# A change to a kernel

A Trainium2 kernel in Tile for eight cores. Each change is traced through the code before it is run; then its result is given, and at the end why.

## The inputs

From the reference program:

~~~python
D_MODEL = 1024
BATCH = 1
SEQ = 256
DEPTH = 2
N_BRANCHES = 4
BRANCH_WIDTH = D_MODEL // N_BRANCHES
MOBA_HEADS = 4
MOBA_HEAD_DIM = BRANCH_WIDTH // MOBA_HEADS
MOBA_BLOCK = 256
MOBA_TOPK = 3
Q_BLOCK = 128
CONV_WIDTH = 3
POOL_WINDOWS = (2, 4, 8, 16)
POOL_GROUP = BRANCH_WIDTH // len(POOL_WINDOWS)
DIFF_HEADS = 4
DIFF_V_DIM = BRANCH_WIDTH // DIFF_HEADS
DIFF_QK_DIM = DIFF_V_DIM // 2
REL_BUCKETS = 32
REL_MAX_DIST = 128
N_ATTN_HEADS = MOBA_HEADS + DIFF_HEADS
N_MIX_SLICES = 10
W_IN_WIDTH = N_MIX_SLICES * BRANCH_WIDTH + N_BRANCHES * D_MODEL
D_FF_DENSE = 2816
N_EXPERTS = 8
TOP_K_EXPERTS = 2
D_FF_EXPERT = 3584
N_DENSE = (DEPTH + 1) // 2
N_MOE = DEPTH // 2
RMS_EPS = 1e-6
SUBLN_EPS = 1e-5
NEG_INF = -1e30
kernel_name = "hybrid_moba_conv_pool_diffattn_moe"
_drawn_inputs = setup_float32
def setup_float32(seed: int = 0) -> dict:
    key = jax.random.key(0)
    ks = jax.random.split(key, 20)
    def nrm(k, shape, scale):
        return jax.random.normal(k, shape, jnp.float32) * scale
    return {
        "x": nrm(ks[0], (BATCH, SEQ, D_MODEL), 1.0),
        "bias_table": nrm(ks[1], (REL_BUCKETS, N_ATTN_HEADS), 0.5),
        "mix_norm_g": 1.0 + nrm(ks[2], (DEPTH, D_MODEL), 0.05),
        "w_in": nrm(ks[3], (DEPTH, D_MODEL, W_IN_WIDTH), D_MODEL ** -0.5),
        "conv_w": nrm(ks[4], (DEPTH, CONV_WIDTH, BRANCH_WIDTH), CONV_WIDTH ** -0.5),
        "pool_w": nrm(ks[5], (DEPTH, len(POOL_WINDOWS), POOL_GROUP, POOL_GROUP), POOL_GROUP ** -0.5),
        "pool_scale": 1.0 + nrm(ks[6], (DEPTH, BRANCH_WIDTH), 0.1),
        "diff_lambda": nrm(ks[7], (DEPTH, 4, DIFF_QK_DIM), 0.1),
        "diff_subln_g": 1.0 + nrm(ks[8], (DEPTH, DIFF_V_DIM), 0.05),
        "branch_proj": nrm(ks[9], (DEPTH, N_BRANCHES, BRANCH_WIDTH, D_MODEL), BRANCH_WIDTH ** -0.5),
        "w_out": nrm(ks[10], (DEPTH, D_MODEL, D_MODEL), D_MODEL ** -0.5),
        "ffn_norm_g": 1.0 + nrm(ks[11], (DEPTH, D_MODEL), 0.05),
        "dense_w1": nrm(ks[12], (N_DENSE, D_MODEL, D_FF_DENSE), D_MODEL ** -0.5),
        "dense_w3": nrm(ks[13], (N_DENSE, D_MODEL, D_FF_DENSE), D_MODEL ** -0.5),
        "dense_w2": nrm(ks[14], (N_DENSE, D_FF_DENSE, D_MODEL), D_FF_DENSE ** -0.5),
        "moe_router": nrm(ks[15], (N_MOE, D_MODEL, N_EXPERTS), D_MODEL ** -0.5),
        "moe_w1": nrm(ks[16], (N_MOE, N_EXPERTS, D_MODEL, D_FF_EXPERT), D_MODEL ** -0.5),
        "moe_w3": nrm(ks[17], (N_MOE, N_EXPERTS, D_MODEL, D_FF_EXPERT), D_MODEL ** -0.5),
        "moe_w2": nrm(ks[18], (N_MOE, N_EXPERTS, D_FF_EXPERT, D_MODEL), D_FF_EXPERT ** -0.5),
        "final_norm_g": 1.0 + nrm(ks[19], (D_MODEL,), 0.05),
    }
def setup_float32(seed=0):
    import zlib
    import numpy as np
    out = dict(_drawn_inputs(seed))
    spreads = {}
    factors = {}
    for name, (base, spread) in spreads.items():
        noise = np.random.default_rng([zlib.crc32(name.encode()), seed]).standard_normal(out[name].shape)
        drawn = base * np.exp(spread * noise) if base else spread * noise
        out[name] = __import__('jax').numpy.asarray(drawn.astype(out[name].dtype))
    for name, factor in factors.items():
        out[name] = (out[name] * factor).astype(out[name].dtype)
    return out
def setup_inputs():
    return {k: jnp.asarray(v).astype(jnp.bfloat16) for k, v in setup_float32(0).items()}
~~~

## The kernel

This version passes the check below. Parts that the changes do not touch are left out, as marked.

~~~python
import math
import numpy as np
import concourse.bass as bass
from concourse import mybir
AX = ("core_a", "core_b", "hbm")
BF = mybir.dt.bfloat16
HF = mybir.dt.float16
F32 = mybir.dt.float32
FR = mybir.dt.float32r
ACT = mybir.ActivationFunctionType
ALU = mybir.AluOpType
X = mybir.AxisListType.X
# ... lines 13 to 15 left out
EPS = 1e-6
SUBLN_EPS = 1e-5
# ... lines 18 to 42 left out
def _tables():
# ... lines 44 to 55 left out
    cst = np.zeros((8, 128, 16), np.float32)
# ... lines 57 to 79 left out
def kernel(tc, ins, outs):
    import ml_dtypes
    nc = tc.nc
    V, S, T, G, SY = nc.vector, nc.scalar, nc.tensor, nc.gpsimd, nc.sync
# ... lines 84 to 92 left out
    KB = 1024
    W0 = 112 * KB
    with tc.sbuf_pool(name="wp", bufs=1) as wp, tc.sbuf_pool(name="cp", bufs=1) as cp, \
# ... lines 96 to 98 left out
        def ps(shape, dtype=F32):
            cnt[0] += 1
            n = 1
            for q in shape[1:]:
                n *= q
            t = pp.tile([128, 2048 // mybir.dt.size(dtype)], dtype, tag="ps", name=f"ps{cnt[0]}")
            v = t[0:shape[0], 0:n]
            if len(shape) == 3:
                v = v.rearrange("p (a b) -> p a b", a=shape[1])
            return v
        def tmp(shape, dtype, tag, pool=None):
            cnt[0] += 1
            return (pool or ap).tile(shape, dtype, tag=tag, name=f"{tag}_{cnt[0]}")
# ... lines 112 to 127 left out
        early, mix, ffn, moe, setup = (region(p) for p in ("early", "mix", "ffn", "moe", "setup"))
        def after(dma, inst):
            tc.add_manual_dep(dma.ins, inst.ins.name, mybir.DependencyInfo(mybir.DependencyClass.Sync, mybir.DependencyReason.DATA), reason="pace")
# ... lines 131 to 135 left out
        S.dma_start(out=c128[:], in_=c128_d[:, :].rearrange("p (a b) -> p a b", a=3))
        ident, tri, flipm = (c128[:, j, :] for j in range(3))
        prm = early([32, 128], BF, "prm")
        V.memset(prm[:], 0.0)
        S.dma_start(out=prm[0:8, :], in_=ins["mix_norm_g"][0].rearrange("(k p) -> k p", p=128))
        ohs = early([33, 512], BF, "ohs")
        G.dma_start(out=ohs[:], in_=oh_d[:, :])
        tcol = early([33, 1], BF, "tcol")
        V.memset(tcol[32:33, :], NEG)
        G.dma_start(out=tcol[0:32, :], in_=ins["bias_table"][:, :])
        prm2 = setup([32, 128], BF, "prm2")
        V.memset(prm2[:], 0.0)
        G.dma_start(out=prm2[1:3, :], in_=ins["ffn_norm_g"][:, :])
        G.dma_start(out=prm2[3:4, :], in_=ins["final_norm_g"][:].rearrange("(a p) -> a p", a=1))
        G.dma_start(out=prm2[4:10, 64:96], in_=ins["conv_w"][:, :, :].rearrange("l i c -> (l i) c"))
        G.dma_start(out=prm2[10:12, 96:128], in_=ins["pool_scale"][:, :])
        G.dma_start(out=prm2[12:14, 0:64], in_=ins["diff_subln_g"][:, :])
        dl = setup([128, 2, 4, 32], BF, "dl")
        G.dma_start(out=dl[:], in_=ins["diff_lambda"][:, :, :].rearrange("l a d -> (l a d)").partition_broadcast(128))
        identh = cp.tile([128, 128], HF, name="identh")
# ... lines 156 to 158 left out
        onesb = cp.tile([128, 128], BF, name="onesb")
# ... lines 160 to 162 left out
        mhalf = cp.tile([128, 2], F32, name="mhalf")
# ... lines 164 to 166 left out
        W = {}
        def w_tile(name, shape, off):
            W[name] = wp.tile(shape, BF, name=name, offset=off)
            return W[name]
        gate_on = [None]
        def ld(out, in_):
            d = SY.dma_start(out=out, in_=in_)
            if gate_on[0] is not None:
                after(d, gate_on[0])
# ... lines 176 to 181 left out
        def load_qkv(l):
            w = ins["w_in"][l].rearrange("(k p) n -> p k n", p=128)
            base = (pid % 4) * 64 + (pid // 4) * 1792
            for j in range(3):
                ld(W[f"wqk{l}"][:, :, 64 * j:64 * j + 64] if j < 2 else W[f"wvp{l}"][:, :, 0:64], w[:, :, bass.ds(base + 256 * j, 64)])
            ld(W[f"wvp{l}"][:, :, 64:128], w[:, :, bass.ds((pid // 2) * 64 + 1536, 64)])
        def load_cv(l):
            w = ins["w_in"][l].rearrange("(k p) n -> p k n", p=128)
            for j in range(3):
                ld(W[f"wcv{l}"][:, :, 32 * j:32 * j + 32], w[:, :, bass.ds(pid * 32 + 768 + 256 * j, 32)])
            ld(W[f"pw{l}"][0:64, :], ins["pool_w"][l, 0])
        def load_g(l, bs):
            w = ins["w_in"][l].rearrange("(k p) n -> p k n", p=128)
            for b in bs:
                ld(W[f"wg{l}"][:, b, :, :], w[:, :, bass.ds(pid * 128 + 2560 + 1024 * b, 128)])
        def load_po(l):
            bp, pj = ins["branch_proj"][l], W[f"pj{l}"]
            for b, p0, h0, nr, nh in ((0, 0, 0, 4, 4), (3, 64, 0, 4, 4), (1, 0, 4, 8, 2), (2, 0, 6, 8, 2)):
                ld(pj[p0:p0 + 16 * nr, h0:h0 + nh, :], bp[b].rearrange("(q h) n -> q h n", h=nh))
            ld(W[f"wo{l}"][:], ins["w_out"][l].rearrange("(p k) n -> p k n", p=128))
        off = mix_tiles(0, W0)
        for nm, shape, n in (("d1", [128, 8, 352], 5632), ("d3", [128, 8, 352], 5632), ("d2", [128, 3, 1024], 6144)):
            w_tile(nm, shape, off)
            off += n
        mix_tiles(1, off)
        cst = cp.tile([128, 16], F32, name="cst")
        xo_b = setup([128, 2, 128], BF, "xo_b")
        PM = wp.tile([128, 2, 256], BF, name="PM", offset=W0 + 55 * KB)
        def first_small():
            SY.dma_start(out=cst[:], in_=cst_d[bass.ds(pid, 1), :, :].rearrange("a p n -> (a p) n"))
            SY.dma_start(out=PM[:], in_=pm_d[bass.ds(pid, 1), :, :].rearrange("a p (i t) -> (a p) i t", i=2))
            SY.dma_start(out=prm2[0:1, :], in_=ins["mix_norm_g"][1:2, bass.ds(pid * 128, 128)])
            SY.dma_start(out=xo_b[:], in_=xv[:, :, bass.ds(pid * 128, 128)])
# ... lines 215 to 226 stand in the diff
        s2 = ins["moe_w2"][0, 0].rearrange("(f p) n -> p f n", p=128)
        def half(which, q, h):
            lst, src, o = ((mw1, s1, 0), (mw2, s2, W0), (mw3, s3, 56 * KB))[which - 1]
            if lst[q] is None:
                shape = [128, 4, 1024] if which == 2 else [128, 8, 512]
                lst[q] = wp.tile(shape, BF, name=f"mw{which}_{q}", offset=o + 8 * KB * q)
            if which == 2:
                ld(lst[q][:, 2 * h:2 * h + 2, :], src[:, 4 * q + 2 * h:4 * q + 2 * h + 2, :])
            else:
                ld(lst[q][:, 4 * h:4 * h + 4, :], src[:, 4 * h:4 * h + 4, 512 * q:512 * q + 512])
        order = [(w, q, h) for q in range(7) for w in (1, 3) for h in range(2)] + [(2, q, h) for q in range(7) for h in range(2)]
        def moe_next(n):
            for _ in range(n):
# ... lines 240 to 245 stand in the diff
                T.matmul(pd, lhsT=identh[:], rhs=src, start=True, stop=True)
        order_guard = tc.manual_schedule(engines={mybir.EngineType.PE, mybir.EngineType.DVE, mybir.EngineType.Activation})
        order_guard.__enter__()
        ss = cp.tile([128, 2], F32, name="ss0")
        junk = early([128, 1024], BF, "junk")
# ... lines 251 to 263 stand in the diff
        V.tensor_copy(brow[:], pb)
        BT = wp.tile([128, 2, 256], BF, name="BT", offset=W0 + 54 * KB)
        bw = brow[0:1, :]
# ... lines 267 to 286 stand in the diff
            return R
        GM1, GF0, GF1, GFIN, CW, PSC, SLN = 0, 1, 2, 3, 4, 10, 12
        par = cp.tile([128, 32], F32, name="par")
        rt = cp.tile([128, 8], F32, name="rt")
        cdg = cp.tile([128, 2, 3, 32], HF, name="cdg")
        gsub = cp.tile([128, 2], F32, name="gsub")
        ls = cp.tile([128, 4], F32, name="ls")
        le = cp.tile([128, 4], F32, name="le")
        neglam = cp.tile([128, 2], F32, name="neglam")
        lamv = cp.tile([128, 2, 2], F32, name="lamv")
        V.memset(lamv[:], 1.0)
        xT = cp.tile([128, 256], F32, name="xT")
        xgo = cp.tile([128, 256], F32, name="xgo")
        gh = cp.tile([128, 4], F32, name="gh")
        lp = setup([128, 4, 32], F32, "lp")
        G.tensor_tensor(lp[:].rearrange("p (l a) d -> p l a d", l=2), dl[:, :, 0::2, :], dl[:, :, 1::2, :], op=ALU.mult)
        def params():
            pt = ps([128, 32], BF)
            T.transpose(pt, prm2[:], ident[0:32, 0:32])
            V.tensor_copy(par[:], pt)
            V.tensor_reduce(ls[:], lp[:], axis=X, op=ALU.add)
            S.activation(le[:], ls[:], ACT.Exp)
            for l in range(2):
                V.tensor_tensor(neglam[:, l:l + 1], le[:, 2 * l + 1:2 * l + 2], le[:, 2 * l:2 * l + 1], op=ALU.subtract)
                V.tensor_scalar(lamv[:, l, 1:2], neglam[:, l:l + 1], -lam_init[l], cst[:, 2:3], op0=ALU.add, op1=ALU.mult)
            for l in range(2):
                V.tensor_scalar(gsub[:, l:l + 1], par[:, SLN + l:SLN + l + 1], cst[:, 5 + l:6 + l], cst[:, 7:8], op0=ALU.mult, op1=ALU.add)
            for j in range(6):
                G.tensor_scalar(cdg[64:96, j // 3, j % 3, :], identh[64:96, 64:96], par[64:96, CW + j:CW + j + 1], None, op0=ALU.mult)
        def params2():
            V.tensor_scalar(gh[:], par[:, 0:4], 0.5, None, op0=ALU.mult)
            px = ps([128, 256], BF)
            for i in range(2):
                T.transpose(px[:, 128 * i:128 * i + 128], xo_b[:, i, :], ident)
            S.copy(out=xT[:], in_=px)
            G.tensor_scalar(xgo[:], xT[:], par[:, GF0:GF0 + 1], None, op0=ALU.mult)
            G.tensor_copy(rt[:], rt_b[:])
        def gather(src, pat="R p f -> S p R f", **kw):
            dst = tmp([128, 8, 256], HF, "gath", gp)
            how = "rearrange" if "p S f" in pat.split("->")[0] else "repeat"
            with tc.collective(replica_groups=RG, shared_outs=[dst[:]], sems=1) as cc:
                inc = cc.remote_dma_broadcast_einops(dst[:], src, remote_sem=cc.sems[0], **{how: pat}, **kw)
                cc.wait_inc(cc.sems[0], inc, acquire=[dst[:]])
            return dst
        def residual(psrc):
            V.scalar_tensor_tensor(xT[:], in0=psrc, scalar=0.5, in1=xT[:], op0=ALU.mult, op1=ALU.add)
        def scaled(out, psrc, gcol):
            return V.scalar_tensor_tensor(out, in0=psrc, scalar=gh[:, gcol:gcol + 1], in1=xgo[:], op0=ALU.mult, op1=ALU.add)
        def prescale(gcol):
            V.tensor_scalar(xgo[:], xT[:], par[:, gcol:gcol + 1], None, op0=ALU.mult)
        def norm_hop(psrc, gcol, gnext):
            xg = tmp([128, 256], HF, "xg")
            scaled(xg[:], psrc, gcol)
            residual(psrc)
            sq = tmp([128, 256], BF, "sq")
            S.activation(sq[:], xT[:], ACT.Square, scale=1.0 / 32)
            pr = ps([128, 2])
            for i in range(2):
                T.matmul(pr[:, i:i + 1], lhsT=sq[:, 128 * i:128 * i + 128], rhs=onesb[:, 0:1], start=True, stop=True)
            warm_pe(xg[:], 10)
            row = tmp([128, 2], F32, "row")
# ... lines 348 to 358 stand in the diff
                i1 = cc.remote_dma_broadcast_einops(xgT[:], xg[:], remote_sem=cc.sems[0], repeat="R p f -> S p R f")
                i2 = cc.remote_dma_broadcast_einops(rows[:], row[:], remote_sem=cc.sems[1], repeat="R p f -> S p R f")
                cc.wait_inc(cc.sems[0], i1, acquire=[xgT[:]])
                cc.wait_inc(cc.sems[1], i2, acquire=[rows[:]])
            prescale(gnext)
            rsum = tmp([128, 2], F32, "rsum")
            V.tensor_reduce(rsum[:], rows[:].rearrange("p r f -> p f r"), axis=X, op=ALU.add)
            rtok = tmp([128, 2], F32, "rtok")
            G.tensor_tensor(rtok[:], rsum[:], mhalf[:], op=ALU.pow)
            return xgT, rtok
        def mixer(l, XG, R, rtok):
            wqk, wvp, wcv, wg, pj, wo, pw = (W[f"{n}{l}"] for n in ("wqk", "wvp", "wcv", "wg", "pj", "wo", "pw"))
# ... lines 371 to 387 stand in the diff
                    T.matmul(sc[i][:, m, :], lhsT=flipm, rhs=BT[:, i, 0:128 * (i + 1)], start=True, stop=False)
                    T.matmul(sc[i][:, m, :], lhsT=Q[:, m, 128 * i:128 * i + 128], rhs=K[:, 0:128 * (i + 1)], start=False, stop=True)
            nm = [mix([128, 2], F32, f"nm{i}") for i in range(2)]
            sm = [mix([128, 2], F32, f"sm{i}") for i in range(2)]
            E = [mix([128, 2, 128], HF, "E0"), mix([128, 2, 256], HF, "E1")]
            for i in (1, 0):
# ... lines 394 to 401 stand in the diff
                    T.matmul(pv[:, i, :], lhsT=XG[:, k, 128 * i:128 * i + 128], rhs=wvp[:, k, :], start=k == 0, stop=k == 7)
# ... lines 403 to 435 stand in the diff
                        T.matmul(pa[1][:, kt, :] if i else pa[0], lhsT=E[i][:, m, 128 * kt:128 * kt + 128], rhs=dm[i][:, m, :], start=m == 0, stop=m == 1)
                if i:
# ... lines 438 to 469 stand in the diff
                V.tensor_scalar(dn[:, i, :], identh[:], rr[:, i:i + 1], None, op0=ALU.mult)
# ... lines 471 to 482 stand in the diff
                incs = [cc.remote_dma_broadcast_einops(Y[:, h0:h1, :], mine[p0:p1, :], remote_sem=sem, repeat="R (p h) f -> S (R p) h f", sizes={"h": nh})
# ... lines 484 to 512 stand in the diff
                T.matmul(pw_, lhsT=wo[:, k, :], rhs=MG[:, k, :], start=k == 0, stop=k == 7)
            return pw_
        def scatter_evac(parts, snd, add=False):
            for h in range(4):
                d = snd[:, 2 * h:2 * h + 2, :]
                if add:
                    r = V.tensor_tensor(d, parts[h], d, op=ALU.add)
                elif h % 2:
                    r = V.tensor_copy(d, parts[h])
                else:
                    r = S.copy(out=d, in_=parts[h])
            return r
        def reduce_hop(snd):
            RV = gather(snd[:], pat="R p S f -> S p R f")
            pr = ps([128, 256])
            for k in range(8):
                T.matmul(pr, lhsT=identh[:], rhs=RV[:, k, :], start=k == 0, stop=k == 7)
            return pr
        XG, rtok = norm_hop(mixer(0, XG, None, rtok), GF0, GM1)
        gT = ffn([128, 3, 256], HF, "gT")
        R = None
        for j in range(3):
            M = 128 if j < 2 else 96
# ... lines 536 to 564 stand in the diff
        residual(pr)
        scaled(xg[:], pr, GF1)
        sqf = moe([128, 256], BF, "sqf")
        S.activation(sqf[:], xT[:], ACT.Square, scale=1.0 / 32)
        xgb = tmp([128, 256], HF, "xg")
        V.tensor_copy(xgb[:], xg[:])
        pt = ps([128, 256], HF)
        pl = ps([128, 2, 16])
        for i in range(2):
            T.matmul(pl[:, i, 0:8], lhsT=xg[:, 128 * i:128 * i + 128], rhs=rt[:], start=True, stop=True)
            T.matmul(pl[:, i, 8:9], lhsT=sqf[:, 128 * i:128 * i + 128], rhs=onesb[:, 0:1], start=True, stop=True)
        for i in range(2):
            T.transpose(pt[:, 128 * i:128 * i + 128], xgb[:, 128 * i:128 * i + 128], identh[:])
        lg = tmp([128, 2, 9], F32, "lg")
        V.tensor_copy(lg[:], pl[:, :, 0:9])
        prescale(GFIN)
        tm = tmp([128, 256], HF, "xg")
        at(S.copy(out=tm[:], in_=pt))
        moe_next(len(order))
        XT = tmp([128, 8, 256], HF, "gath", gp)
        LG = cp.tile([128, 8, 18], F32, name="LG")
        with tc.collective(replica_groups=RG, shared_outs=[XT[:], LG[:]], sems=2) as cc:
            i2 = cc.remote_dma_broadcast_einops(LG[:], lg[:].rearrange("p a b -> p (a b)"), remote_sem=cc.sems[1], repeat="R p f -> S p R f")
            i1 = cc.remote_dma_broadcast_einops(XT[:], tm[:], remote_sem=cc.sems[0], repeat="R p f -> S p R f")
            cc.wait_inc(cc.sems[1], i2, acquire=[LG[:]])
            cc.wait_inc(cc.sems[0], i1, acquire=[XT[:]])
        lgs = cp.tile([128, 2, 9], F32, name="lgs")
        V.tensor_reduce(lgs[:].rearrange("p a b -> p (a b)"), LG[:].rearrange("p r f -> p f r"), axis=X, op=ALU.add)
        rm = cp.tile([128, 2], F32, name="rm")
        V.tensor_scalar(rm[:], lgs[:, :, 8], EPS, None, op0=ALU.add)
        G.tensor_tensor(rm[:], rm[:], mhalf[:], op=ALU.pow)
        m8 = cp.tile([128, 2, 8], F32, name="m8")
# ... lines 597 to 615 stand in the diff
        def sel_tile(c0, n, scal, tag):
            t = tmp([128, 2, n], HF, tag)
            p = pos
            if c0:
                p = tmp([128, 2], F32, tag + "p")
                V.tensor_scalar(p[:], pos[:], -float(c0), None, op0=ALU.add)
            for i in range(2):
                V.tensor_scalar(t[:, i, :], iota[:, 0:n], p[:, i:i + 1], scal[:, i:i + 1], op0=ALU.is_equal, op1=ALU.mult)
            return t
        sel0 = sel_tile(0, CAP, rm, "sel")
        V.tensor_copy(ntok[:], ppos[0:1, 2:3])
        dd = cp.tile([128, 2], F32, name="dd")
        V.tensor_tensor(dd[:], m8[:, :, 1], m8[:, :, 0], op=ALU.subtract)
        V.tensor_tensor(dd[:], dd[:], rm[:], op=ALU.mult)
        ee = cp.tile([128, 2], F32, name="ee")
        S.activation(ee[:], dd[:], ACT.Exp)
        w12 = cp.tile([128, 2, 2], F32, name="w12")
        V.tensor_scalar(w12[:, :, 0], ee[:], 1.0, None, op0=ALU.add)
        V.reciprocal(w12[:, :, 0], w12[:, :, 0])
        V.tensor_tensor(w12[:, :, 1], w12[:, :, 0], ee[:], op=ALU.mult)
        V.tensor_tensor(eq[:], eq[:], w12[:], op=ALU.mult)
        gate = cp.tile([128, 2], F32, name="gate")
        V.tensor_reduce(gate[:], eq[:], axis=X, op=ALU.add)
        def expert_pass(c0, C, sel):
            nf = 512 // C
            HG = mo.tile([128, 8, C], HF, name=f"HG{c0}", offset=8512)
            for h in range(0, 8, nf):
                kk = min(nf, 8 - h)
                ph = ps([128, nf, C])
                for k in range(kk):
                    for i in range(2):
                        T.matmul(ph[:, k, :], lhsT=XT[:, h + k, 128 * i:128 * i + 128], rhs=sel[:, i, :], start=i == 0, stop=i == 1)
                if (h // nf) % 2:
# ... lines 649 to 664 stand in the diff
                p1, p3 = ps([128, nf, C]), ps([128, nf, C])
                for p, w in ((p1, mw1), (p3, mw3)):
                    for j in range(n):
                        q, fo = divmod(f0 + j, 4)
                        for k in range(8):
                            T.matmul(p[:, j, :], lhsT=w[q][:, k, 128 * fo:128 * fo + 128], rhs=HG[:, k, :], start=k == 0, stop=k == 7)
                t = mo.tile([128, nf, C], HF, name=f"mt{c0}_{gi}", offset=10944)
# ... lines 672 to 677 stand in the diff
                py = [ps([128, 512]) for _ in range(2)]
                for f, n in [(f, n) for f in range(26) for n in range(2)] + [(f, n) for n in range(2) for f in (26, 27)]:
                    T.matmul(py[n][0:M, :], lhsT=GT[:, f, a:a + M], rhs=mw2[f // 4][:, f % 4, 512 * n:512 * n + 512], start=f == 0, stop=f == 27)
                for n in range(2):
                    o = 512 * n
                    S.copy(out=Ysb[0:M, o:o + 256], in_=py[n][0:M, 0:256])
                    V.tensor_copy(Ysb[0:M, o + 256:o + 512], py[n][0:M, 256:512])
                Ys.append(Ysb)
            parts = []
            for h in range(4):
                po = ps([128, 2, 256])
                for e in range(2):
                    m = 2 * h + e
                    for ci, (a, M) in enumerate(chunks):
                        T.matmul(po[:, e, :], lhsT=Ys[ci][0:M, 128 * m:128 * m + 128], rhs=selT[ci][0:M, :], start=ci == 0, stop=ci == len(chunks) - 1)
                parts.append(po)
            return parts
        snd = tmp([128, 8, 256], HF, "gath", gp)
        scatter_evac(expert_pass(0, CAP, sel0), snd)
# ... lines 697 to 703 stand in the diff
        sqf = tmp([128, 256], BF, "sq")
        S.activation(sqf[:], xT[:], ACT.Square, scale=1.0 / 32)
        pt = ps([128, 256], HF)
        pl = ps([128, 2])
        for i in range(2):
            T.transpose(pt[:, 128 * i:128 * i + 128], xgb[:, 128 * i:128 * i + 128], identh[:])
        for i in range(2):
            T.matmul(pl[:, i:i + 1], lhsT=sqf[:, 128 * i:128 * i + 128], rhs=onesb[:, 0:1], start=True, stop=True)
        tm = tmp([128, 256], HF, "xg")
        S.copy(out=tm[:], in_=pt)
        lg = tmp([128, 2], F32, "lgf")
        V.tensor_scalar(lg[:], pl, EPS / 8, None, op0=ALU.add)
        XT2 = tmp([128, 8, 256], HF, "gath", gp)
        LG2 = cp.tile([128, 8, 2], F32, name="LG2")
        with tc.collective(replica_groups=RG, shared_outs=[XT2[:], LG2[:]], sems=2) as cc:
            i2 = cc.remote_dma_broadcast_einops(LG2[:], lg[:], remote_sem=cc.sems[1], repeat="R p f -> S p R f")
            i1 = cc.remote_dma_broadcast_einops(XT2[:], tm[:], remote_sem=cc.sems[0], repeat="R p f -> S p R f")
            cc.wait_inc(cc.sems[1], i2, acquire=[LG2[:]])
            cc.wait_inc(cc.sems[0], i1, acquire=[XT2[:]])
        l2 = cp.tile([128, 2], F32, name="l2")
        V.tensor_reduce(l2[:], LG2[:].rearrange("p r f -> p f r"), axis=X, op=ALU.add)
        rf = cp.tile([128, 2], F32, name="rf")
        G.tensor_tensor(rf[:], l2[:], mhalf[:], op=ALU.pow)
        fin = mo.tile([128, 2, 8, 128], BF, name="fin", offset=0)
        x2v = XT2[:].rearrange("p r (i d) -> p i r d", i=2)
        V.tensor_scalar(fin[:, 0], x2v[:, 0], rf[:, 0:1], None, op0=ALU.mult)
        V.tensor_scalar(fin[:, 1], x2v[:, 1], rf[:, 1:2], None, op0=ALU.mult)
# ... lines 731 to 733 left out
~~~

## The check

Each version is built for the chip and then run in the instruction-level simulator with its race detector on. The run must end, and the outputs must be finite and agree with the reference within bounds. A version can fail by a data race, a semaphore race, a deadlock, NaN or inf, wrong values, a read of memory that it has not written, or a refusal by the build. The simulator fills memory that was never written with NaN and refuses most reads of bytes that still belong to an earlier tile. Tile gives a tile its slot at its first write; tiles of one tag take their slots in the order in which the code first writes them, while other ready work may be reordered; a deadlock over slots is found when the kernel is built.

## Change 1, to the kernel above

~~~diff
--- before.py
+++ after.py
@@ -215,12 +215,13 @@
         load_qkv(0)
         first_small()
         load_cv(0)
-        load_g(0, range(4))
+        load_g(0, (1, 2, 0, 3))
         load_po(0)
         SY.dma_start(out=iota[:], in_=iota_d[:, :])
         SY.dma_start(out=rt_b[:], in_=ins["moe_router"][0])
-        for nm, src in (("d1", "dense_w1"), ("d3", "dense_w3")):
+        def load_d13(nm, src):
             ld(W[nm][:], ins[src][0].rearrange("(k p) n -> p k n", p=128))
+        load_d13("d1", "dense_w1")
         mw1, mw3, mw2 = [None] * 7, [None] * 7, [None] * 7
         s1 = ins["moe_w1"][0, 0].rearrange("(k p) n -> p k n", p=128)
         s3 = ins["moe_w3"][0, 0].rearrange("(k p) n -> p k n", p=128)
@@ -240,6 +241,23 @@
                 half(*order.pop(0))
         def at(inst):
             gate_on[0] = inst
+        def loads_A(l):
+            if l == 0:
+                load_d13("d3", "dense_w3")
+                ld(W["d2"][0:96, 2, :], ins["dense_w2"][0, 256:352])
+            else:
+                moe_next(2)
+        def loads_B(l):
+            if l == 0:
+                ld(W["d2"][:, 0:2, :], ins["dense_w2"][0, 0:256].rearrange("(k p) n -> p k n", p=128))
+            else:
+                moe_next(1)
+        def loads_C():
+            load_qkv(1)
+            load_cv(1)
+            load_g(1, (1, 2, 0, 3))
+        def loads_D():
+            load_po(1)
         def warm_pe(src, n):
             pd = ps([128, 256])
             for _ in range(n):
@@ -251,13 +269,24 @@
         for i in range(2):
             S.activation(junk[:], xin[:, i, :], ACT.Square, scale=1.0 / 32, accum_out=ss[:, i:i + 1])
         px = [ps([128, 512], BF).rearrange("p (k t) -> p k t", k=2) for _ in range(4)]
+        g0 = cp.tile([128, 8], F32, name="g0")
         for i in range(2):
             for k in range(8):
                 T.transpose(px[k // 2][:, k % 2, 128 * i:128 * i + 128], xin[:, i, 128 * k:128 * k + 128], ident)
-        pt = ps([128, 8], BF)
-        T.transpose(pt, prm[0:8, :], ident[0:8, 0:8])
-        g0 = cp.tile([128, 8], F32, name="g0")
-        V.tensor_copy(g0[:], pt)
+            if i == 0:
+                pt = ps([128, 8], BF)
+                T.transpose(pt, prm[0:8, :], ident[0:8, 0:8])
+                V.tensor_copy(g0[:], pt)
+        rtok = tmp([128, 2], F32, "rtok")
+        XG = tmp([128, 8, 256], HF, "gath", gp)
+        for k in range(8):
+            if k in (2, 4, 7):
+                S.activation(XG[:, k, :], px[k // 2][:, k % 2, :], ACT.Copy, scale=g0[:, k:k + 1])
+            else:
+                V.tensor_scalar(XG[:, k, :], px[k // 2][:, k % 2, :], g0[:, k:k + 1], None, op0=ALU.mult)
+            if k == 0:
+                V.tensor_scalar(ss[:], ss[:], EPS, None, op0=ALU.add)
+                G.tensor_tensor(rtok[:], ss[:], mhalf[:], op=ALU.pow)
         pb = ps([1, 512])
         T.matmul(pb, lhsT=tcol[:], rhs=ohs[:], start=True, stop=True)
         brow = early([1, 512], BF, "brow")
@@ -267,20 +296,12 @@
         for i in (1, 0):
             n = 128 * (i + 1)
             G.dma_start(out=BT[:, i, 0:n], in_=bass.AP(tensor=bw.tensor, offset=bw.offset + 128 - 128 * i, ap=[list(bw.ap[0]), [1, 128], [1, n]]))
-        rtok = tmp([128, 2], F32, "rtok")
-        V.tensor_scalar(ss[:], ss[:], EPS, None, op0=ALU.add)
-        G.tensor_tensor(rtok[:], ss[:], mhalf[:], op=ALU.pow)
-        XG = tmp([128, 8, 256], HF, "gath", gp)
-        for k in range(8):
-            if k in (2, 4, 7):
-                S.activation(XG[:, k, :], px[k // 2][:, k % 2, :], ACT.Copy, scale=g0[:, k:k + 1])
-            else:
-                V.tensor_scalar(XG[:, k, :], px[k // 2][:, k % 2, :], g0[:, k:k + 1], None, op0=ALU.mult)
         def bcast(rtok):
             dg = tmp([128, 2, 128], FR, "dg")
             pR = ps([128, 256])
+            V.tensor_scalar(dg[:, 0, :], ident, rtok[:, 0:1], None, op0=ALU.mult)
+            S.activation(dg[:, 1, :], ident, ACT.Copy, scale=rtok[:, 1:2])
             for i in range(2):
-                V.tensor_scalar(dg[:, i, :], ident, rtok[:, i:i + 1], None, op0=ALU.mult)
                 T.matmul(pR[:, 128 * i:128 * i + 128], lhsT=onesr[:], rhs=dg[:, i, :], start=True, stop=True)
             R = tmp([128, 256], F32, "R")
             S.copy(out=R[:], in_=pR)
@@ -348,11 +369,9 @@
             gC = V.tensor_scalar(row[:], pr, EPS / 8, None, op0=ALU.add)
             at(gC)
             if gcol == GF0:
-                load_g(1, (1, 2, 3))
-                load_po(1)
-                moe_next(2)
+                loads_C()
             else:
-                moe_next(8)
+                moe_next(7)
             xgT = tmp([128, 8, 256], HF, "gath", gp)
             rows = tmp([128, 8, 2], F32, "rows")
             with tc.collective(replica_groups=RG, shared_outs=[xgT[:], rows[:]], sems=2) as cc:
@@ -371,17 +390,19 @@
             mine = tmp([128, 256], HF, "mine")
             pq = ps([128, 256])
             for k in range(8):
-                m0 = T.matmul(pq, lhsT=wqk[:, k, :], rhs=XG[:, k, :], start=k == 0, stop=k == 7)
-            if R is None:
-                R = bcast(rtok)
+                T.matmul(pq, lhsT=wqk[:, k, :], rhs=XG[:, k, :], start=k == 0, stop=k == 7)
             pc = ps([96, 256])
             for k in range(8):
+                if k == 4 * l:
+                    R = bcast(rtok)
                 T.matmul(pc, lhsT=wcv[:, k, :], rhs=XG[:, k, :], start=k == 0, stop=k == 7)
             Q = mix([64, 2, 256], HF, "Q")
             K = mix([64, 256], HF, "K")
             V.tensor_tensor(K[:], pq[64:128], R[64:128, :], op=ALU.mult)
             for m in range(2):
                 V.scalar_tensor_tensor(Q[:, m, :], in0=pq[0:64], scalar=cst[0:64, m:m + 1], in1=R[0:64, :], op0=ALU.mult, op1=ALU.mult)
+            if l == 0:
+                params()
             sc = [ps([128, 2, 128]), ps([128, 2, 256])]
             for i in (1, 0):
                 for m in range(2):
@@ -394,8 +415,6 @@
                 V.tensor_reduce(nm[i][:], sc[i], axis=X, op=ALU.max, negate=True)
                 for m in range(2):
                     S.activation(E[i][:, m, :], sc[i][:, m, :], ACT.Exp, bias=nm[i][:, m:m + 1], accum_out=sm[i][:, m:m + 1])
-            if l == 0:
-                params()
             pv = ps([128, 2, 128])
             for i in range(2):
                 for k in range(8):
@@ -403,33 +422,35 @@
             cv = mix([96, 3, 256], F32, "cv")
             u = mix([96, 258], HF, "u")
             G.memset(u[64:96, 0:2], 0.0)
-            for j in (2, 0, 1):
+            for j in (2, 0):
                 V.tensor_tensor(cv[64:96, j, :], pc[32 * j:32 * j + 32], R[32 * j:32 * j + 32, :], op=ALU.mult)
-            VP = mix([128, 2, 128], HF, "VP")
             G.tensor_tensor(u[64:96, 2:258], cv[64:96, 2, :], cv[64:96, 0, :], op=ALU.mult)
             th = mix([128, 4, 256], HF, "th")
-            def gates(h):
-                pg = ps([128, 2, 256])
+            pg = [ps([128, 2, 256])]
+            todo = [(g, b, k) for g in range(2) for b in range(2) for k in range(8)]
+            def fill(n):
+                for _ in range(min(n, len(todo))):
+                    g, b, k = todo.pop(0)
+                    if g == 1 and len(pg) == 1:
+                        pg.append(ps([128, 2, 256]))
+                    T.matmul(pg[g][:, b, :], lhsT=wg[:, ((1, 2), (0, 3))[g][b], k, :], rhs=XG[:, k, :], start=k == 0, stop=k == 7)
+            def gate_act(g):
+                z = mix([128, 2, 256], F32, f"z{g}")
                 for b in range(2):
-                    for k in range(8):
-                        T.matmul(pg[:, b, :], lhsT=wg[:, 2 * h + b, k, :], rhs=XG[:, k, :], start=k == 0, stop=k == 7)
-                return pg
-            def gate_act(h, pg):
-                z = mix([128, 2, 256], F32, f"z{h}")
-                for b in range(2):
-                    V.tensor_tensor(z[:, b, :], pg[:, b, :], R[:], op=ALU.mult)
-                S.activation(th[:, 2 * h:2 * h + 2, :], z[:], ACT.Tanh, scale=0.5)
-            pg0 = gates(0)
+                    V.tensor_tensor(z[:, b, :], pg[g][:, b, :], R[:], op=ALU.mult)
+                S.activation(th[:, 2 * g:2 * g + 2, :], z[:], ACT.Tanh, scale=0.5)
+            fill(8)
             rs = [mix([128, 2], F32, f"rs{i}") for i in range(2)]
             dm = [mix([128, 2, 128], HF, f"dm{i}") for i in range(2)]
             pa = [ps([128, 128]), ps([128, 2, 128])]
             AT = [mix([128, 128], HF, "AT0"), mix([128, 2, 128], HF, "AT1")]
+            VP = mix([128, 2, 128], HF, "VP")
+            for i in range(2):
+                S.activation(VP[:, i, :], pv[:, i, :], ACT.Copy, scale=rtok[:, i:i + 1])
             for i in (1, 0):
                 V.reciprocal(rs[i][:], sm[i][:])
-                V.tensor_tensor(rs[i][:], rs[i][:], lamv[:, l, :], op=ALU.mult)
                 for m in range(2):
-                    V.tensor_scalar(dm[i][:, m, :], identh[:], rs[i][:, m:m + 1], None, op0=ALU.mult)
-                V.tensor_scalar(VP[:, 1 - i, :], pv[:, 1 - i, :], rtok[:, 1 - i:2 - i], None, op0=ALU.mult)
+                    V.tensor_scalar(dm[i][:, m, :], identh[:], rs[i][:, m:m + 1], lamv[:, l, m:m + 1], op0=ALU.mult, op1=ALU.mult)
             for i in (1, 0):
                 for kt in range(i + 1):
                     for m in range(2):
@@ -438,32 +459,34 @@
                     S.copy(out=AT[1][:], in_=pa[1])
                 else:
                     V.tensor_copy(AT[0][:], pa[0])
-            po = ps([128, 2, 64])
+            V.tensor_tensor(cv[64:96, 1, :], pc[32:64], R[32:64, :], op=ALU.mult)
             pl = ps([64, 256])
             for i in range(2):
                 T.matmul(pl, lhsT=VP[:, i, 64:128], rhs=PM[:, i, :], start=i == 0, stop=i == 1)
+            po = ps([128, 2, 64])
             T.matmul(po[:, 1, :], lhsT=AT[1][:, 0, :], rhs=VP[:, 0, 0:64], start=True, stop=False)
             T.matmul(po[:, 1, :], lhsT=AT[1][:, 1, :], rhs=VP[:, 1, 0:64], start=False, stop=True)
             T.matmul(po[:, 0, :], lhsT=AT[0][:], rhs=VP[:, 0, 0:64], start=True, stop=True)
-            plb = mix([64, 256], HF, "plb")
-            S.copy(out=plb[:], in_=pl)
             pcv = ps([128, 256])
             for j in range(3):
                 T.matmul(pcv[64:96], lhsT=cdg[64:96, l, j, :], rhs=u[64:96, j:j + 256], start=j == 0, stop=j == 2, tile_position=(64, 64))
+            plb = mix([64, 256], HF, "plb")
+            S.copy(out=plb[:], in_=pl)
             so = mix([128, 2], F32, "so")
             jk = mix([128, 64], BF, "jk")
             for i in (1, 0):
                 S.activation(jk[:], po[:, i, :], ACT.Square, scale=0.125, accum_out=so[:, i:i + 1])
+            rr = mix([128, 2], F32, "rr")
+            V.tensor_scalar(so[:], so[:], SUBLN_EPS, None, op0=ALU.add)
+            G.tensor_tensor(rr[:], so[:], cst[:, 8:10], op=ALU.pow)
             on = mix([128, 2, 64], HF, "on")
             V.tensor_copy(on[:], po)
             V.tensor_tensor(mine[64:96, :], pcv[64:96], cv[64:96, 1, :], op=ALU.mult)
-            V.tensor_scalar(so[:], so[:], SUBLN_EPS, None, op0=ALU.add)
-            rr = mix([128, 2], F32, "rr")
-            G.tensor_tensor(rr[:], so[:], cst[:, 8:10], op=ALU.pow)
+            fill(3)
             py = ps([128, 256])
             T.matmul(py[96:128], lhsT=pw[0:64, :], rhs=plb[:], start=True, stop=True, tile_position=(0, 96))
             S.activation(mine[96:128, :], py[96:128], ACT.Copy, scale=par[96:128, PSC + l:PSC + l + 1])
-            warm_pe(AT[1][:].rearrange("p a b -> p (a b)"), 10)
+            fill(8)
             dn = mix([128, 2, 128], HF, "dn")
             pn = ps([64, 256])
             for i in range(2):
@@ -471,12 +494,7 @@
                 T.matmul(pn[:, 128 * i:128 * i + 128], lhsT=on[:, i, :], rhs=dn[:, i, :], start=True, stop=True)
             gA = V.tensor_scalar(mine[0:64, :], pn, gsub[0:64, l:l + 1], None, op0=ALU.mult)
             at(gA)
-            if l == 0:
-                ld(W["d2"][:, 0:2, :], ins["dense_w2"][0, 0:256].rearrange("(k p) n -> p k n", p=128))
-                ld(W["d2"][0:96, 2, :], ins["dense_w2"][0, 256:352])
-                load_qkv(1)
-            else:
-                moe_next(2)
+            loads_A(l)
             Y = tmp([128, 8, 256], HF, "gath", gp)
             parts = ((64, 96, 4, 6, 2), (96, 128, 6, 8, 2), (0, 64, 0, 4, 4))
             with tc.collective(replica_groups=RG, shared_outs=[Y[:]], sems=3) as cc:
@@ -484,29 +502,31 @@
                         for sem, (p0, p1, h0, h1, nh) in zip(cc.sems, parts)]
                 for sem, inc, (_, _, h0, h1, _) in zip(cc.sems, incs, parts):
                     cc.wait_inc(sem, inc, acquire=[Y[:, h0:h1, :]])
+            fill(32)
+            gate_act(0)
+            gate_act(1)
             if l == 0:
                 params2()
-            pg1 = gates(1)
-            gate_act(0, pg0)
-            gate_act(1, pg1)
             pps = [ps([128, 2, 256]) for _ in range(2)]
-            for b, (p0, p1, hs) in enumerate(((0, 64, range(4)), (0, 128, (4, 5)), (0, 128, (6, 7)), (64, 128, range(4)))):
+            def proj(b, slot, p0, p1, hs):
                 for h in hs:
-                    T.matmul(pps[b // 2][:, b % 2, :], lhsT=pj[p0:p1, h, :], rhs=Y[p0:p1, h, :], start=h == hs[0], stop=h == hs[-1], tile_position=(p0, 0))
+                    T.matmul(pps[slot // 2][:, slot % 2, :], lhsT=pj[p0:p1, h, :], rhs=Y[p0:p1, h, :], start=h == hs[0], stop=h == hs[-1], tile_position=(p0, 0))
             mm = mix([128, 4, 256], HF, "mm")
-            for h in range(2):
+            m2 = mix([128, 3, 256], HF, "m2")
+            def weigh(h):
                 V.scalar_tensor_tensor(mm[:, 2 * h:2 * h + 2, :], in0=th[:, 2 * h:2 * h + 2, :], scalar=1.0, in1=pps[h], op0=ALU.add, op1=ALU.mult)
-            m2 = mix([128, 2, 256], HF, "m2")
-            V.tensor_tensor(m2[:], mm[:, 0:2, :], mm[:, 2:4, :], op=ALU.add)
+                V.tensor_tensor(m2[:, h, :], mm[:, 2 * h, :], mm[:, 2 * h + 1, :], op=ALU.add)
+            proj(1, 0, 0, 128, (4, 5))
+            proj(2, 1, 0, 128, (6, 7))
+            weigh(0)
+            proj(0, 2, 0, 64, range(4))
+            proj(3, 3, 64, 128, range(4))
+            weigh(1)
             mg = tmp([128, 256], HF, "mg")
             gB = V.tensor_tensor(mg[:], m2[:, 0, :], m2[:, 1, :], op=ALU.add)
             at(gB)
-            if l == 0:
-                load_cv(1)
-                load_g(1, (0,))
-            else:
-                moe_next(2)
-            warm_pe(mg[:], 13)
+            loads_B(l)
+            warm_pe(XG[:, 0, :], 18)
             MG = gather(mg[:], pat="R (p h) f -> S (R p) h f", sizes={"h": 8})
             pw_ = ps([128, 256])
             for k in range(8):
@@ -536,29 +556,36 @@
             pa = ps([128, 2, 256])
             for w, d in enumerate(("d1", "d3")):
                 for k in range(8):
+                    if j == 0 and w == 1 and k == 4:
+                        R = bcast(rtok)
                     T.matmul(pa[0:M, w, :], lhsT=W[d][:, k, 128 * j:128 * j + M], rhs=XG[:, k, :], start=k == 0, stop=k == 7)
-                if R is None:
-                    R = bcast(rtok)
             z = ffn([128, 2, 256], F32, f"z{j}")
-            for w in range(2):
-                V.tensor_tensor(z[0:M, w, :], pa[0:M, w, :], R[0:M, :], op=ALU.mult)
             t = ffn([128, 256], F32, f"tf{j}")
+            V.tensor_tensor(z[0:M, 0, :], pa[0:M, 0, :], R[0:M, :], op=ALU.mult)
             S.activation(t[0:M, :], z[0:M, 0, :], ACT.Tanh, scale=0.5)
+            V.tensor_tensor(z[0:M, 1, :], pa[0:M, 1, :], R[0:M, :], op=ALU.mult)
             V.scalar_tensor_tensor(t[0:M, :], in0=t[0:M, :], scalar=1.0, in1=z[0:M, 0, :], op0=ALU.add, op1=ALU.mult)
             V.tensor_tensor(gT[0:M, j, :], t[0:M, :], z[0:M, 1, :], op=ALU.mult)
-        parts = []
-        for h in range(4):
-            po = ps([128, 2, 256])
+        parts = [ps([128, 2, 256]) for _ in range(4)]
+        def w2mm(h, js):
             for e in range(2):
                 m = 2 * h + e
-                for j in range(3):
+                for j in js:
                     M = 128 if j < 2 else 96
-                    T.matmul(po[:, e, :], lhsT=W["d2"][0:M, j, 128 * m:128 * m + 128], rhs=gT[0:M, j, :], start=j == 0, stop=j == 2)
-            parts.append(po)
+                    T.matmul(parts[h][:, e, :], lhsT=W["d2"][0:M, j, 128 * m:128 * m + 128], rhs=gT[0:M, j, :], start=j == 0, stop=j == 2)
+        for h in range(3):
+            for e in range(2):
+                m = 2 * h + e
+                T.matmul(parts[h][:, e, :], lhsT=W["d2"][:, 0, 128 * m:128 * m + 128], rhs=gT[:, 0, :], start=True, stop=False)
+                T.matmul(parts[h][:, e, :], lhsT=W["d2"][:, 1, 128 * m:128 * m + 128], rhs=gT[:, 1, :], start=False, stop=False)
         snd = tmp([128, 8, 256], HF, "gath", gp)
-        at(scatter_evac(parts, snd))
-        moe_next(1)
-        warm_pe(snd[:, 7, :], 18)
+        for h in range(4):
+            w2mm(h, (2,) if h < 3 else range(3))
+            d = snd[:, 2 * h:2 * h + 2, :]
+            ev = V.tensor_copy(d, parts[h]) if h % 2 else S.copy(out=d, in_=parts[h])
+        at(ev)
+        loads_D()
+        warm_pe(XG[:, 0, :], 15)
         XG, rtok = norm_hop(reduce_hop(snd), GM1, GF1)
         pr = mixer(1, XG, None, rtok)
         xg = moe([128, 256], F32, "xgf")
@@ -597,19 +624,19 @@
         ix = cp.tile([128, 2, 8], mybir.dt.uint32, name="ix")
         for i in range(2):
             V.max(out=m8[:, i, :], in_=lgs[:, i, 0:8])
+        for i in range(2):
             V.max_index(out=ix[:, i, :], in_max=m8[:, i, :], in_values=lgs[:, i, 0:8])
         eq = cp.tile([128, 2, 2], F32, name="eq")
         V.tensor_scalar(eq[:], ix[:, :, 0:2], cst[:, 4:5], None, op0=ALU.is_equal)
+        eqb = cp.tile([128, 2, 2], BF, name="eqb")
+        V.tensor_copy(eqb[:], eq[:])
         mask = cp.tile([128, 2], F32, name="mask")
         V.tensor_reduce(mask[:], eq[:], axis=X, op=ALU.add)
-        maskb = cp.tile([128, 2], BF, name="maskb")
-        V.tensor_copy(maskb[:], mask[:])
         ppos = ps([128, 4])
-        T.matmul(ppos[:, 0:1], lhsT=tri, rhs=maskb[:, 0:1], start=True, stop=True)
-        T.matmul(ppos[:, 1:2], lhsT=onesb[:], rhs=maskb[:, 0:1], start=True, stop=False)
-        T.matmul(ppos[:, 1:2], lhsT=tri, rhs=maskb[:, 1:2], start=False, stop=True)
-        T.matmul(ppos[:, 2:3], lhsT=onesb[:], rhs=maskb[:, 0:1], start=True, stop=False)
-        T.matmul(ppos[:, 2:3], lhsT=onesb[:], rhs=maskb[:, 1:2], start=False, stop=True)
+        for o, ws in enumerate(((tri, None), (onesb[:], tri), (onesb[:], onesb[:]))):
+            mms = [(w, i, j) for i, w in enumerate(ws) if w is not None for j in range(2)]
+            for q, (w, i, j) in enumerate(mms):
+                T.matmul(ppos[:, o:o + 1], lhsT=w, rhs=eqb[:, i, j:j + 1], start=q == 0, stop=q == len(mms) - 1)
         pos = cp.tile([128, 2], F32, name="pos")
         V.tensor_tensor(pos[:], ppos[:, 0:2], mask[:], op=ALU.mult)
         ntok = cp.tile([1, 1], mybir.dt.int32, name="ntok")
@@ -649,16 +676,17 @@
                     V.tensor_copy(HG[:, h:h + kk, :], ph[:, 0:kk, :])
                 else:
                     S.copy(out=HG[:, h:h + kk, :], in_=ph[:, 0:kk, :])
-            selg = sel_tile(c0, C, gate, f"selg{c0}")
             chunks = [(a, min(128, C - a)) for a in range(0, C, 128)]
             selT = []
-            for a, n in chunks:
-                pst = ps([128, 256], HF)
-                for i in range(2):
-                    T.transpose(pst[0:n, 128 * i:128 * i + 128], selg[:, i, a:a + n], identh[:])
-                t = tmp([128, 256], HF, f"selT{c0}_{a}")
-                S.copy(out=t[0:n, :], in_=pst[0:n, :])
-                selT.append(t)
+            def make_selT():
+                selg = sel_tile(c0, C, gate, f"selg{c0}")
+                for a, n in chunks:
+                    pst = ps([128, 256], HF)
+                    for i in range(2):
+                        T.transpose(pst[0:n, 128 * i:128 * i + 128], selg[:, i, a:a + n], identh[:])
+                    t = tmp([128, 256], HF, f"selT{c0}_{a}")
+                    S.copy(out=t[0:n, :], in_=pst[0:n, :])
+                    selT.append(t)
             GT = mo.tile([128, 28, C], HF, name=f"GT{c0}", offset=0)
             groups = [(f, min(nf, 28 - f)) for f in range(0, 28, nf)]
             for gi, (f0, n) in enumerate(groups):
@@ -672,6 +700,8 @@
                 S.activation(t[:, 0:n, :], p1[:, 0:n, :], ACT.Tanh, scale=0.5)
                 V.scalar_tensor_tensor(t[:, 0:n, :], in0=t[:, 0:n, :], scalar=1.0, in1=p1[:, 0:n, :], op0=ALU.add, op1=ALU.mult)
                 V.tensor_tensor(GT[:, f0:f0 + n, :], t[:, 0:n, :], p3[:, 0:n, :], op=ALU.mult)
+                if gi == 1:
+                    make_selT()
             Ys = []
             for ci, (a, M) in enumerate(chunks):
                 Ysb = mo.tile([128, 1024], HF, name=f"Ysb{c0}_{ci}", offset=8512) if ci == 0 else tmp([24, 1024], HF, "Ysb1")
@@ -697,7 +727,14 @@
         nreg = nc.values_load(ntok[0:1, 0:1], min_val=0, max_val=256)
         with tc.If(nreg > CAP):
             scatter_evac(expert_pass(CAP, 256 - CAP, sel_tile(CAP, 256 - CAP, rm, "selo")), snd, add=True)
-        pr = reduce_hop(snd)
+        RV = gather(snd[:], pat="R p S f -> S p R f")
+        r4 = mo.tile([128, 4, 256], HF, name="r4", offset=0)
+        V.tensor_tensor(r4[:], RV[:, 0:4, :], RV[:, 4:8, :], op=ALU.add)
+        r2 = mo.tile([128, 2, 256], F32, name="r2", offset=2048)
+        V.tensor_tensor(r2[:], r4[:, 0:2, :], r4[:, 2:4, :], op=ALU.add)
+        pr = tmp([128, 256], F32, "R")
+        V.tensor_tensor(pr[:], r2[:, 0, :], r2[:, 1, :], op=ALU.add)
+        pr = pr[:]
         xgb = tmp([128, 256], HF, "xg")
         residual(pr)
         scaled(xgb[:], pr, GFIN)
~~~

### Trace

1. Hunks in order.
 - Loads: `load_g` order becomes (1, 2, 0, 3). d3, d2, the layer-1 weights and some of the MoE halves move into `loads_A` to `loads_D`.
 - Opening: the `pt`/`g0` transpose sits between the two `px` sweeps, and `XG` and `rtok` come before `pb`. `bcast` splits `dg` over two engines.
 - `norm_hop`: load counts change.
 - Mixer head: `bcast` falls inside the `pc` group, and `params` moves up.
 - Mixer middle: `gates` becomes `fill` with the list `pg`; `VP` moves to ScalarE; `lamv` becomes a second pointer scalar; `cv` slice 1 is made later; `rr` is made earlier.
 - Mixer tail: gate and projection slots are permuted, `m2` gets 3 slots, and warm-ups read `XG`.
 - Dense FFN: `bcast` inside the d3 group; four `parts` banks; the w2 product is split into j = 0, 1 and j = 2.
 - Router: `maskb` becomes `eqb`.
 - Expert: `make_selT` runs after group 1.
 - Last hop: VectorE adds replace the identity matmuls.

2. Loads. `load_d13("d3", "dense_w3")` and both d2 loads run in layer 0, in `loads_A(0)` and `loads_B(0)`, before the dense loop is written. `load_qkv(1)`, `load_cv(1)` and `load_g(1, ...)` run in `loads_C`, under `gcol == GF0`, and `load_po(1)` after the dense evacuation. All four precede `mixer(1, ...)`. MoE halves taken early are 7 + 2 + 1 = 10, and `moe_next(len(order))` takes the remainder: `order` has 28 + 14 = 42 entries, so 32 remain. Here `len(order)` matches exactly. Every weight has a writer under its own name.

3. Opening. Are `g0` and `ss` ready when read? `V.tensor_copy(g0[:], pt)` is written before the `XG` loop, and `ss` is accumulated by the two Square activations above it. Live banks are four `px`, `pt`, then `pb`: six. `pt` has its own bank, so its transpose cannot disturb `px`. Nothing here fails.

4. `bcast` inside an open group. With l = 1 it is called at k = 4 of `pc`. `pR` is a separate `ps` tile, hence a separate bank, since each tile is 2048 bytes. Its `start=True` clears only its own bank's bits, so `pc` keeps accumulating. The dense call at w = 1, k = 4 has the same shape: `pR` is again another tile. `rtok` is an argument of the mixer and is written before it.

5. `fill`. The list runs g, b, k, 32 entries. The first `fill(8)` does g0 b0 k0..7. `fill(3)` does g0 b1 k0..2. The next `fill(8)` does g0 b1 k3..7, then appends `pg[1]` and does g1 b0 k0..2. `fill(32)` does the last 13. Does b1's `start=True` at k = 0 harm b0 in the same bank? b0 has already had its k = 7, so its data stay and no further add follows. The same holds for g1. These groups are sequential within their bank.

6. Bank supply. `pg[0]` lives from the first `fill` to `gate_act(0)`, which follows `gA` on VectorE, and `gA` needs `pn`. Could `pn` wait on `pg[0]`'s slot? By then pq, pR, sc, pv and pa have had their last reads, and `pc` is read by the `cv` slice 1 product before `pl`. Slots come from a free pool, so `pn` takes one of those. The number of buffers of `pp` is on a left-out line; PSUM holds 8 banks, and the live set stays below that. No cycle shows.

7. Gate order. g0 holds branches 1, 2 and goes to `th[0:2]`; g1 holds 0, 3 and goes to `th[2:4]`. `proj(1, 0...)`, `proj(2, 1...)`, `proj(0, 2...)`, `proj(3, 3...)` use matching slots. Each slot's chain ends before the next begins in its bank. `m2[:, 0]` and `m2[:, 1]` are written by `weigh`; slot 2 is never read.

8. Scalars and engines. `dm` takes `rs` and `lamv`, both F32 and so of one dtype, as the Trainium skill's VectorE page requires of two pointer scalars. `params` precedes it, and `V.memset(lamv[:], 1.0)` fills the remaining column. `VP` on ScalarE reads PSUM legally.

9. Dense w2. `parts = [ps([128, 2, 256]) for _ in range(4)]`: each is 512 fp32, one whole bank, with e = 0 in columns 0..255 and e = 1 in 256..511. PE order for h = 0:
 - m = 0: j = 0 into e0 with `start=True, stop=False`, bits of the bank cleared, e0 bits set; j = 1 adds.
 - m = 1: j = 0 into e1 with `start=True`; j = 1 adds.
 - later, `w2mm(0, (2,))`: j = 2 into e0 with `start=j == 0`, false; then j = 2 into e1.
 
 Is e0's bit still set at its j = 2? The Trainium skill's PSUM page says a `first_mm` matmul clears the bits of the whole 2 KiB bank over the quadrants written, and that a second one makes the first open group's next matmul overwrite its partial sum. All 128 partitions are written, so m = 1's start clears e0's bits in every quadrant. Then e0's j = 2 finds the bits clear and overwrites the sum of j = 0 and j = 1. e1 stays right.

10. Extent. h = 1 and h = 2 repeat it: m = 2 and m = 4 are lost likewise. h = 3 uses `range(3)` with e0 closed before e1 starts, so it is right. Blocks m = 0, 2, 4 keep only 96 of 352 rows of the product on every core. PE order is fixed by `manual_schedule`, so this holds on every run. The old loop closed each e before the next.

11. Does it reach the output? `snd` carries these blocks, `reduce_hop` sums them over cores, and `residual(psrc)` in `norm_hop` adds half the sum to `xT`. Three of eight feature blocks lose 256/352 of the dense contribution, which also feeds mixer 1 and the router. All values remain finite: j = 2 wrote real data.

12. Remaining places. `ppos`: three column groups, each ended before the next starts; tri and ones over `eqb` with j = 0, 1 sum to the mask product. `make_selT` runs at `gi == 1`; `nf` is 512 // C, and `selT` is read only after all groups. `r4` takes bytes 0..2047 and `r2` 2048..4095 of `mo`, where GT is dead; `fin` takes 4096 bytes from 0 after `pr` is read out. The warm-ups read `XG` before the following gather on PE, so that slot can be freed.

13. Forecast. The dense split leaves two accumulation groups open in one bank, each begun with a start flag, and on a chip the first silently loses its partial sum. On a chip no error is raised, nothing becomes NaN, and no order is missing, so there a comparison with the reference is what should catch it. No earlier build or race fault was found.

Verdict before the run: it gives wrong values (chance of passing: 4 in 100).

### Result

The version failed with a data race.

~~~text
concourse.bass_interp.WorkerRaceCondition: Worker process crashed during simulation: 1 (exit code 1), 2 (exit code 1), 4 (exit code 1), 5 (exit code 1), 6 (exit code 1), 7 (exit code 1)
Worker 1 raised bass_rust.PsumBankConflict: PSUM bank conflict (core 0): PE WRITE(ps67_471) and the earlier PE WRITE(ps67_471) both use PSUM bank 5, partitions 0-31, and nothing orders them: the earlier instruction is PE instruction #238 and engine PE is only synchronized with PE instructions through #192. PSUM collision: two Tensor Engine matmuls from different row tiles (stationary operands at SBUF partitions 0 and 64, tiling mode 64x128) write the same PSUM bank quadrant (partitions 0-127 and 0-127) without ordering. The PE array runs different row tiles of one tiling mode concurrently; on  [cut]
Prior Instruction I-483 :  PE Matmult out=[dt.float32@ps67_471_set:[[512, 128], [1, 256]]] in=[dt.float16@gath_62_432_set+768:[[2048, 64], [1, 256]], dt.bfloat16@pj0_152_set+384:[[1024, 64], [1, 128]]] start_tensor_calc=False stop_tensor_calc=True tile_size=(64, 128) tile_position=(0, 0) ldweights=False  layer=timed_kernel
Current Instruction I-484 :  PE Matmult out=[dt.float32@ps67_471_set+256:[[512, 128], [1, 256]]] in=[dt.float16@gath_62_432_set+131072:[[2048, 64], [1, 256]], dt.bfloat16@pj0_152_set+65536:[[1024, 64], [1, 128]]] start_tensor_calc=True stop_tensor_calc=False tile_size=(64, 128) tile_position=(64, 0) ldweights=False  layer=timed_kernel
Prior Instruction Traceback:
File "kernel.py", line 551, in kernel
XG, rtok = norm_hop(mixer(0, XG, None, rtok), GF0, GM1)
File "kernel.py", line 522, in mixer
proj(0, 2, 0, 64, range(4))
File "kernel.py", line 513, in proj
T.matmul(pps[slot // 2][:, slot % 2, :], lhsT=pj[p0:p1, h, :], rhs=Y[p0:p1, h, :], start=h == hs[0], stop=h == 
~~~

## Trying a fix

PE instruction I-483 (#238, stationary rows 0-63) and I-484 (partition 65536/1024 = 64) both write `ps67_471`, bank 5, unordered; the message is cut after "concurrently; on". I-483 is the h = 3 matmul of `proj(0, 2, 0, 64, range(4))`. The next PE matmul, I-484, opens `proj(3, 3, 64, 128, range(4))` at column 256. `slot // 2` puts both in `pps[1]`; the old order gave branches 0 and 3 different banks. The new slot order set this off. One repair is a bank per row tile. A third `pps` bank keeps the branch order. Queue order does not separate different row tiles of one tiling mode. Step 9's separate fault, two open groups in each of `parts[0:3]`, is also mended: only e = 0 starts early, and e = 1 starts after it closes.

~~~diff
--- before.py
+++ after.py
@@ -508,12 +508,13 @@
             if l == 0:
                 params2()
-            pps = [ps([128, 2, 256]) for _ in range(2)]
+            pps = [ps([128, 2, 256]) for _ in range(3)]
             def proj(b, slot, p0, p1, hs):
                 for h in hs:
-                    T.matmul(pps[slot // 2][:, slot % 2, :], lhsT=pj[p0:p1, h, :], rhs=Y[p0:p1, h, :], start=h == hs[0], stop=h == hs[-1], tile_position=(p0, 0))
+                    T.matmul(pps[max(0, slot - 1)][:, slot % 2, :], lhsT=pj[p0:p1, h, :], rhs=Y[p0:p1, h, :], start=h == hs[0], stop=h == hs[-1], tile_position=(p0, 0))
             mm = mix([128, 4, 256], HF, "mm")
             m2 = mix([128, 3, 256], HF, "m2")
             def weigh(h):
-                V.scalar_tensor_tensor(mm[:, 2 * h:2 * h + 2, :], in0=th[:, 2 * h:2 * h + 2, :], scalar=1.0, in1=pps[h], op0=ALU.add, op1=ALU.mult)
+                for s in (2 * h, 2 * h + 1):
+                    V.scalar_tensor_tensor(mm[:, s, :], in0=th[:, s, :], scalar=1.0, in1=pps[max(0, s - 1)][:, s % 2, :], op0=ALU.add, op1=ALU.mult)
                 V.tensor_tensor(m2[:, h, :], mm[:, 2 * h, :], mm[:, 2 * h + 1, :], op=ALU.add)
             proj(1, 0, 0, 128, (4, 5))
@@ -571,9 +572,9 @@
             for e in range(2):
                 m = 2 * h + e
-                for j in js:
+                for j in (js if e == 0 else range(3)):
                     M = 128 if j < 2 else 96
                     T.matmul(parts[h][:, e, :], lhsT=W["d2"][0:M, j, 128 * m:128 * m + 128], rhs=gT[0:M, j, :], start=j == 0, stop=j == 2)
         for h in range(3):
-            for e in range(2):
+            for e in (0,):
                 m = 2 * h + e
                 T.matmul(parts[h][:, e, :], lhsT=W["d2"][:, 0, 128 * m:128 * m + 128], rhs=gT[:, 0, :], start=True, stop=False)
~~~

Slots 0 and 1 share bank 0 of `pps`, both with full-height matmuls; slots 2 and 3 now have one bank each, so the two row tiles never meet. In `parts`, e = 0 closes before e = 1 starts, so no start flag cuts a sum. The new risk is one more live PSUM bank, but the gate banks have already been read in program order. A later fault may have been hidden, since the run stopped in layer 0. Chance of passing: 82 in 100.

The patched version passed the check.

The run confirms that the patched version passes the check; it was not run on a chip. The patch cures both faults, though only the PSUM collision had been seen in a run, and neither mend was tested alone. It gives up the early j = 0, 1 matmuls of e = 1, six of twelve, splits each `weigh` product in two, and takes one more PSUM bank. The printed lines show no other place to mend.

## Why change 1 failed

The rule comes from the PSUM page of the Trainium skill: matmuls of different row tiles may run concurrently, and must not write the same PSUM bank quadrant at once. Before the change, branch 0 wrote `pps[0]` and branch 3 wrote `pps[1]`, with the full-height branches 1 and 2 issued between them. The reordering put both into `pps[1]`, one directly after the other.

A run on hardware would be hit too: the same page reports error 1004 for such pairs from 4 fp32 columns up, and these write 256.

The trace in hindsight. Step 7 went wrong: "Each slot's chain ends before the next begins in its bank." It took PE issue order as enough, and never compared the `p0` values 0 and 64 with the bank that `slot // 2` gives. `tile_position=(p0, 0)` and the two adjacent calls showed the collision before the run. Step 13's "no order is missing" falls with it.

Steps 9 and 10 do not explain this result, which arose in `mixer(0, ...)`, ahead of the dense code. By the zero-region rule their finding still holds on a chip, but the run stopped before that code.

To carry over. When matmuls with a `tile_position` are reordered or given other output slots, list the row tile and the bank of each. Two matmuls from different row tiles of one tiling mode must not write one bank quadrant with only queue order between them, even in disjoint columns; separate banks are the simple remedy.
